# A change to a kernel

A Trainium2 kernel in raw Bass. Each change is traced through the code before it is run; then its result is given, and at the end why.

## The inputs

From the reference program:

~~~python
D_MODEL = 2048
BATCH = 1
SEQ = 512
DEPTH = 1
N_MIXERS = 4
N_SWA = (DEPTH + 3) // N_MIXERS
N_RWKV = (DEPTH + 2) // N_MIXERS
N_MLSTM = (DEPTH + 1) // N_MIXERS
N_FOX = DEPTH // N_MIXERS
SWA_HEAD_DIM = 64
SWA_HEADS = D_MODEL // SWA_HEAD_DIM
SWA_KV_HEADS = SWA_HEADS // 8
SWA_GROUP = SWA_HEADS // SWA_KV_HEADS
SWA_WIDTH = SWA_HEADS * SWA_HEAD_DIM
SWA_KV_WIDTH = SWA_KV_HEADS * SWA_HEAD_DIM
SWA_IN = 2 * SWA_WIDTH + 2 * SWA_KV_WIDTH
SWA_WINDOW = 128
SWA_BLOCK = 128
REL_BUCKETS = 32
REL_MAX_DIST = 128
RWKV_HEAD_DIM = 64
RWKV_HEADS = D_MODEL // RWKV_HEAD_DIM
RWKV_DECAY_LORA = 96
RWKV_AAA_LORA = 96
RWKV_N_MIX = 6
MLSTM_HEADS = 8
MLSTM_V_DIM = D_MODEL // MLSTM_HEADS
MLSTM_QK_DIM = MLSTM_V_DIM // 2
MLSTM_QK_WIDTH = MLSTM_HEADS * MLSTM_QK_DIM
MLSTM_V_WIDTH = MLSTM_HEADS * MLSTM_V_DIM
MLSTM_IN = 2 * MLSTM_QK_WIDTH + 3 * MLSTM_V_WIDTH + 2 * MLSTM_HEADS
MLSTM_CHUNK = 128
FOX_HEAD_DIM = 64
FOX_HEADS = D_MODEL // FOX_HEAD_DIM
FOX_BLOCK = 128
def setup_inputs(seed=0):
    out = dict(first_inputs(seed))
    for name, value in second_inputs(seed + 1).items():
        if name != "x":
            out[name + "_2"] = value
    return out
def setup_inputs(seed=0):
    import zlib
    import numpy as np
    out = dict(_drawn_inputs(seed))
    spreads = {}
    factors = {'swa_norm': 4.499,
     'swa_q_gain': 8.0,
     'swa_k_gain': 8.0,
     'swa_sinks': 8.0,
     'norm_w_2': 3.905,
     'q_norm_w_2': 8.0,
     'k_norm_w_2': 7.46,
     'lambda_q1_2': 4.056,
     'lambda_k1_2': 2.952,
     'subln_w_2': 8.0}
    for name, (base, spread) in spreads.items():
        noise = np.random.default_rng([zlib.crc32(name.encode()), seed]).standard_normal(out[name].shape)
        drawn = base * np.exp(spread * noise) if base else spread * noise
        out[name] = __import__('jax').numpy.asarray(drawn.astype(out[name].dtype))
    for name, factor in factors.items():
        out[name] = (out[name] * factor).astype(out[name].dtype)
    return out
~~~

## The kernel

This version passes the check below. Parts that the changes do not touch are left out, as marked.

~~~python
import math
from contextlib import ExitStack
import numpy as np
import concourse.bass as bass
from concourse import mybir
P = 128
TOK = 512
META = 16
ALL = META + TOK
D = 2048
KC = D // P
NB = TOK // P
QTR = KC // 4
POINTS = 8
HEADS, KV, HD = 32, 4, 64
SWA_K = HEADS * HD
SWA_V = SWA_K + KV * HD
SWA_GATE = SWA_V + KV * HD
UNITS = 4
BUCKETS, MAX_DIST = 32, 128
REL_COLS = 3 * P - 1
REL_PITCH = 4 * P
# ... lines 23 to 39 left out
def shape_constants():
    f = np.float32
    eye = np.eye(P, dtype=f)
    head_ones = np.kron(np.eye(2), np.ones((HD, HD))).astype(f)
# ... lines 44 to 46 left out
    before = (k < m).astype(f)
# ... lines 48 to 69 left out
def build(nc, x, rel_bias, norm1, w_in1, q_gain1, k_gain1, sinks, w_out1, meta, norm2, w_in2, q_gain2, k_gain2,
          lq1, lk1, lq2, lk2, subln, w_out2, c_mats, c_rope, c_causal, c_strict, c_rel, rel_rows, x1, out):
    with ExitStack() as ctx:
        def sb(name, shape, dt=F32, scope=ctx):
            return scope.enter_context(nc.sbuf_tensor(name, shape, dt))
# ... lines 75 to 78 left out
        raw = sb("raw", [P, 2, KC, P])
# ... lines 80 to 84 left out
        ident, head_ones, ones, before = (mats[:, i, :] for i in range(4))
        gnorm = sb("gnorm", [P, 2, KC])
        row_eps = sb("row_eps", [P, NB])
        gains = sb("gains", [P, 6])
        ssq = sb("ssq", [P, 2, NB + 1])
        rstd = sb("rstd", [P, 2, NB + 1])
        eps = sb("eps", [P, 2])
        chain_raw = sb("chain_raw", [P, ALL])
# ... lines 93 to 95 left out
        chain_sq = sb("chain_sq", [P, ALL])
        chain_rs = sb("chain_rs", [P, ALL])
# ... lines 98 to 103 left out
        kd_h = sb("kd_h", [P, 2, TOK], F32R, scope=shared)
        shared.close()
        lk_l = sb("lk_l", [P, TOK], F32R)
        later_h = sb("later_h", [P, TOK], F32R)
        one = ExitStack()
# ... lines 109 to 118 stand in the diff
        kh2 = sb("kh2", [P, KV, TOK], F32R, scope=one)
        kl2 = sb("kl2", [P, KV, TOK], F32R, scope=one)
        v2 = sb("v2", [P, KV, NB, 2, HD], scope=one)
        qn = sb("qn", [P, TOK], scope=one)
        qs = sb("qs", [P, 2, TOK], F32R, scope=one)
        sg1 = sb("sg1", [P, TOK], scope=one)
        pT1 = sb("pT1", [P, 2, 4 * P], scope=one)
        st1 = sb("st1", [P, 8, 8], scope=one)
        rq = sb("rq", [P, 2, 2 * NB], scope=one)
# ... lines 128 to 130 left out
        one.close()
# ... lines 132 to 170 left out
        G = ps("G", [P, 4, TOK])
        S = ps("S", [P, 2, TOK])
        T = ps("T", [P, TOK])
        O = ps("O", [P, TOK])
        raw_in = [sem(f"raw_in{i}") for i in range(2)]
# ... lines 176 to 186 left out
        rel_mm, rel_ok, rel_out = sem("rel_mm"), sem("rel_ok"), sem("rel_out")
        sink_ok, sinku_ok, bias_in = sem("sink_ok"), sem("sinku_ok"), [sem(f"bias_in{i}") for i in range(2)]
        kv_raw, kv_stat, kv_ln, kv_rs, kv_n, kv_t, kv_v, kv_hi, kv_lo = (
            sem(n) for n in ("kv_raw", "kv_stat", "kv_ln", "kv_rs", "kv_n", "kv_t", "kv_v", "kv_hi", "kv_lo"))
        kv_ev = sem("kv_ev")
# ... lines 192 to 217 left out
        b_z, b_abs, b_e, b_ln, b_sp, b_lk, b_c, b_a, b_pv, b_zero, b_sum, b_kh, b_kl, b_lh, b_ll, b_out = (
            sem("b_" + n) for n in ("z", "abs", "e", "ln", "sp", "lk", "c", "a", "pv", "zero", "sum", "kh", "kl", "lh", "ll",
# ... lines 220 to 222 left out
        def after(eng, s, value):
            if not isinstance(value, int) or value > 0:
                eng.wait_ge(s, value)
        w1_v = w_in1.rearrange("(c p) n -> p c n", p=P)
# ... lines 227 to 260 left out
        def _(sp):
            def weights(tile, slot, w_v, col):
                for part, s in enumerate((raw_in[slot], raw_late[slot])):
                    c = slice(part * KC // 2, part * KC // 2 + KC // 2)
                    after(sp, w_lo, 4 * (tile - 2) + 2 * part + 2)
                    sp.dma_start(raw[:, slot, c, :], w_v[:, c, ds(col, P)]).then_inc(s, 16)
            sp.dma_start(mats[:, :, :], c_mats.rearrange("k p m -> p k m")).then_inc(mats_in, 16)
            def x_columns(t):
# ... lines 269 to 277 stand in the diff
                x_columns(t)
            for g in range(1, KV):
                kv_weights(g)
            def unit_loads(i, g):
                u = 4 * i + g
                weights(T_UNIT + 2 * u, 0, w1_v, P * (4 * g + i))
                weights(T_UNIT + 2 * u + 1, 1, w1_v, SWA_GATE + P * (4 * g + i))
            for g in range(KV):
                unit_loads(0, g)
            for i in range(1, UNITS):
                for g in range(KV):
# ... lines 289 to 300 left out
            def x_tile(c, i, half):
                if isinstance(c, int) and c == 0:
                    sp.wait_ge(a_out, 8 * UNITS)
# ... lines 304 to 306 left out
            def x1_store(c, half):
                sp.wait_ge(x1_sum, c + 1)
                sp.dma_start(x1_v[:, ds(c, 1), :].rearrange("p a n -> p (a n)"),
                             mixed[:, ds(c, 1), :].rearrange("p a n -> p (a n)")).then_inc(x1_out, 16)
            def x1_tile(c, i, half):
                if isinstance(c, int) and c == 0:
                    sp.wait_ge(d_out, N2)
                    sp.wait_ge(b_out, N2)
# ... lines 315 to 317 left out
            def out_store(c, half):
                sp.wait_ge(y_sum, c + 1)
# ... lines 320 to 335 left out
            sp.wait_ge(x1_out, 16 * KC)
# ... lines 337 to 339 left out
            for half in range(2):
                sp.wait_ge(y_out[half], 16 * (KC // 2))
        @block.gpsimd
        def _(pool):
            for col, g in enumerate((q_gain1, k_gain1, q_gain2, k_gain2)):
                for half in range(2):
                    pool.dma_start(gains[HD * half:HD * half + HD, col:col + 1],
                                   g.rearrange("(p a) -> p a", a=1)).then_inc(c_in, 16)
            pool.dma_start(gains[:, 4:5], subln.rearrange("(p a) -> p a", a=1)).then_inc(c_in, 16)
            pool.dma_start(sink[:, 1, :], sinks.rearrange("(a n) -> a n", a=1).broadcast_to([P, HEADS])).then_inc(c_in, 16)
            pool.dma_start(relw[:, :], rel_bias).then_inc(c_in, 16)
            pool.dma_start(relc[:, :, :], c_rel.rearrange("k p m -> p k m")).then_inc(c_in, 16)
            def bias_rows(i, g):
                after(pool, a_neg, 8 * (4 * i + g - 1))
                pool.dma_start(bias[:, g % 2, :, :],
# ... lines 355 to 365 stand in the diff
                after(pool, a_es, 8 * (u - 1))
# ... lines 367 to 377 stand in the diff
            pool.dma_start(strict, c_strict.rearrange("k p m -> p k m")).then_inc(m_in, 16)
            for n, v in enumerate((lq1, lk1, lq2, lk2)):
                pool.dma_start(lamv[:, n, :], v.rearrange("(a n) -> a n", a=1).broadcast_to([P, HD])).then_inc(m_in, 16)
            pool.dma_start(rope[:, :, :], c_rope.rearrange("k p m -> p k m")).then_inc(c2_in, 16)
            pool.dma_start(causal[:, :], c_causal).then_inc(c2_in, 16)
            def sb_query_weights(h):
                after(pool, w_lo, 4 * (T_HEAD + 8 * h + SBQ - 2) + 4)
                pool.dma_start(raw[:, 0, :, :], w2_v[:, :, ds(P * h, P)]).then_inc(sbq_in, 16)
# ... lines 386 to 389 left out
        def _(pe):
            def product(dst, slot, k, cols, last, chunk_done):
                for n, (w, v) in enumerate(((wh, xh), (wh, xl), (wl, xh))):
# ... lines 393 to 426 left out
            pe.transpose(T[:, 0:2 * KC], gain_rows, ident[0:2 * KC, 0:2 * KC]).then_inc(gain_t, 1)
            for c in range(4):
                x_transpose_in(c)
            def first_factors():
                pe.wait_ge(diag_ok, NB)
                for t in range(NB):
                    mm = pe.matmul(O[:, P * t:P * t + P], ones, diag[:, t, :], start=True, stop=True)
                mm.then_inc(rs1_mm, 1)
# ... lines 435 to 448 stand in the diff
            for g in range(KV):
# ... lines 450 to 459 stand in the diff
            def swa_stat(u):
                after(pe, q_sq, u + 1)
                after(pe, a_pT, 4 * u)
                for j in range(NB):
                    mm = pe.matmul(G[:, 2, 2 * j:2 * j + 2], chain_sq[:, P * j:P * j + P], head_ones[:, 0:P:HD],
                                   start=True, stop=True)
                mm.then_inc(q_stat, 1)
            def swa_scores(u, g, j):
                a, width = (0, P) if j == 0 else (P * (j - 1), 2 * P)
                if j == 0:
                    after(pe, q_lo, 2 * u + 2)
                    pe.wait_ge(kv_lo, 2 * KV)
                after(pe, a_ev, 4 * u + j - 1)
                for hh in range(2):
                    q_block = qs[:, hh, P * j:P * j + P]
                    dst = S[:, j % 2, 2 * P * hh:2 * P * hh + width]
                    pe.matmul(dst, q_block, kh2[:, g, a:a + width], start=True, stop=False)
                    mm = pe.matmul(dst, q_block, kl2[:, g, a:a + width], start=False, stop=True)
# ... lines 478 to 487 left out
            def swa_values(u, g, j):
                after(pe, a_pT, 4 * u + j + 1)
                if j == 0:
                    pe.wait_ge(kv_v, KV)
# ... lines 492 to 494 left out
                dst = (G[:, 3, :] if j >= 2 else O[:, :])[:, 2 * P * (j % 2):2 * P * (j % 2) + 2 * P]
                blocks = [0] if j == 0 else [j - 1, j]
                for s, b in enumerate(blocks):
                    mm = pe.matmul(dst, v2[:, g, b, :, :].rearrange("p a n -> p (a n)"),
# ... lines 499 to 507 left out
                    swa_scores(u, g, SWA_S[m])
                if m in SWA_PV:
                    swa_values(u, g, SWA_PV[m])
            def swa_window(i, g, attend):
                u, gp = 4 * i + g, window(i, g)[1]
# ... lines 513 to 520 stand in the diff
                after(pe, q_sq, u)
                gemm(T_UNIT + 2 * u, 0, [G[:, 0, :]], PLAIN, query_step)
                if isinstance(u, int) and u == 0:
                    pe.wait_ge(kv_ln, 2)
                after(pe, g_ev, u)
                gemm(T_UNIT + 2 * u + 1, 1, [G[:, 1, :]], PLAIN, lambda p: swa_step(u, g, p))
            for g in range(KV):
                swa_window(0, g, attend=g > 0)
            for i in range(1, UNITS):
                for g in range(KV):
                    swa_window(i, g, attend=True)
            for m in range(8, 16):
                swa_step(4 * UNITS - 1, 3, m)
            def x_transpose(c, half):
                after(pe, r_in[half], 8 * (c - half) + 16)
                after(pe, r_col, c)
                src = chain_sq if half else chain_raw
# ... lines 538 to 540 left out
            def meta_transpose():
                pe.wait_ge(meta_rows, 1)
                pe.wait_ge(a_out, 8 * UNITS)
# ... lines 544 to 546 left out
            def out1_tile(i, half, last=False):
                c = 2 * i + half
                first = isinstance(c, int) and c == 0
                if first:
                    pe.wait_ge(q_lo, 2 * 4 * UNITS)
                    pe.wait_ge(q_sq, 4 * UNITS)
                    pe.wait_ge(g_ev, 4 * UNITS)
                    pe.wait_ge(a_pT, 4 * 4 * UNITS)
# ... lines 555 to 606 left out
            def value_rows(two, count, first, rest):
                after(pe, v_raw, count)
                for t in range(NB):
                    pe.transpose(G[:, two[0], P * t:P * t + P], chain_raw[:, first + P * t:first + P * t + P], ident)
                pe.transpose(G[0:META, two[1], 0:P], chain_raw[:, rest:rest + META], ident).then_inc(v_t, 1)
# ... lines 612 to 621 left out
            def df_step(h, m):
# ... lines 623 to 668 left out
                if m == 27:
                    after(pe, d_sq, h + 1)
                    pe.matmul(T[:, :], ones, chain_sq[:, 0:TOK], start=True, stop=True).then_inc(d_stat, 1)
# ... lines 672 to 712 left out
            def head(h, attend):
                for ti, (name, _, two, with_meta) in enumerate(TILES2):
# ... lines 715 to 721 left out
                    def at_point(p, ti=ti):
# ... lines 723 to 730 left out
                        elif attend:
# ... lines 732 to 741 left out
            with pe.Fori(1, N2) as h:
                head(h, attend=True)
            for m in range(32):
                sb_step(N2 - 1, m)
            out2_block()
# ... lines 747 to 758 stand in the diff
                return raw_in[slot], loads[slot] + 16 * (i + 1)
            def head_loaded(h, ti):
                if ti == SBQ:
                    return sbq_in, 16 * (h + 1)
                if ti % 2:
                    return raw_in[1], HEAD_LOADS[1] + 64 * h + 16 * (ti // 2 + 1)
                return raw_in[0], HEAD_LOADS[0] + 48 * h + 16 * (ti // 2 + (ti < SBQ))
            def split(pair, slot, quarter, loaded):
                if quarter == 2 and loaded[0] is raw_in[slot] and len(loaded) == 2:
                    act.wait_ge(raw_late[slot], loaded[1] - KV_LOADS)
# ... lines 769 to 772 left out
                A(wh[:, slot, q, :], raw[:, slot, q, :], ACT.Copy).then_inc(w_hi, 1)
            def row_sum(t):
                A(kh2[:, :, :].rearrange("p a b -> p (a b)"), rows[:, t, :], ACT.Square,
# ... lines 776 to 778 left out
            def x_hi_of(c):
                act.wait_ge(t_done, c + 1)
                A(xh[:, c, META:ALL], x_bank(c), ACT.Copy, scale=gnorm[:, 0, c:c + 1]).then_inc(x_hi, 1)
# ... lines 782 to 798 left out
            act.wait_ge(sq_act, 2)
            act.wait_ge(sq_dve, 2)
            A(rstd[:, 0, 0:NB], ssq[:, 0, 0:NB], ACT.Ln, bias=eps[:, 0:1], scale=1.0 / D).then_inc(rs_done, 1)
            act.wait_ge(rs_done, 1)
# ... lines 803 to 837 stand in the diff
                    A(qs[HD * hh:HD * hh + HD, hh, :], G[HD * hh:HD * hh + HD, 0, :], ACT.Copy).then_inc(q_hi, 1)
            def q_rstd(u):
                after(act, q_var, u + 1)
                A(rq[:, 1, :], rq[:, 0, :], ACT.Ln).then_inc(q_ln, 1)
                after(act, q_ln, u + 1)
                after(act, a_ev, 4 * u)
                A(rq[:, 1, :], rq[:, 1, :], ACT.Exp, scale=-0.5).then_inc(q_rs, 1)
            def swa_evict(u, j):
                width = P if j == 0 else 2 * P
# ... lines 847 to 853 stand in the diff
                    mm = A(p1[:, 2 * (j % 2) + hh, 0:width], S[:, j % 2, 2 * P * hh:2 * P * hh + width], ACT.Copy,
                           scale=rq[:, 1, n:n + 1])
                mm.then_inc(a_ev, 1)
            def swa_exp(u, g, j):
                width = P if j == 0 else 2 * P
                for hh in range(2):
# ... lines 860 to 862 left out
                    A(p, p, ACT.Exp, bias=st1[:, n, 0:1], scale=-1.0, accum_out=st1[:, n, 1:2]).then_inc(a_exp, 1)
                    after(act, sinku_ok, u + 1)
                    A(st1[:, n, 2:3], sink_u[:, g % 2, 1, hh:hh + 1], ACT.Exp, bias=st1[:, n, 0:1]).then_inc(a_es, 1)
            def swa_pT(u, j):
# ... lines 867 to 869 left out
                A(pT1[:, j % 2, 0:width], (G[:, 2, :] if j % 2 else T[:, :])[:, 0:width], ACT.Copy).then_inc(a_pT, 1)
            def gate_exp(u):
                after(act, g_ev, u + 1)
                after(act, g_ok, u)
                A(gate_e[:, :], gate_in[:, :], ACT.Exp, scale=-1.0).then_inc(g_act, 1)
                after(act, g_act, 3 * u + 1)
                A(gate_e[:, :], gate_e[:, :], ACT.Ln, bias=1.0).then_inc(g_act, 1)
            def gate_sigmoid(u):
                after(act, g_act, 3 * u + 2)
                A(gate_e[:, :], gate_e[:, :], ACT.Exp, scale=-1.0).then_inc(g_act, 1)
# ... lines 880 to 892 left out
                if m == 11:
                    gate_sigmoid(u)
            def swa_window(i, g, attend):
                u = 4 * i + g
# ... lines 897 to 908 stand in the diff
                    swa_step(u, g, m)
                    if m % 2 == 0:
                        split(T_UNIT // 2 + u + 1, 0, m // 2, unit_loaded(u + 1, 0))
            for g in range(KV):
                swa_window(0, g, attend=g > 0)
            for i in range(1, UNITS):
                for g in range(KV):
                    swa_window(i, g, attend=True)
            for m in range(8, 16):
                swa_step(4 * UNITS - 1, 3, m)
            def mixed_hi():
                for c in range(KC):
                    A(xh[:, c, META:ALL], mixed[:, c, :], ACT.Copy).then_inc(split_hi, 1)
            def x_column(c, half):
                after(act, r_t, c + 1)
                after(act, x1_sum, c - 1)
                A((gate_e if half else chain_rs)[:, 0:TOK], T[:, :], ACT.Copy).then_inc(r_col, 1)
# ... lines 926 to 930 left out
            def x1_hi(c):
                act.wait_ge(chunk_free, c + 1) if c < KC - 1 else act.wait_ge(tile_done, T_OUT1 + KC)
                act.wait_ge(x1_sum, c + 1)
                A(xh[:, c, META:ALL], mixed[:, c, :], ACT.Copy, scale=gnorm[:, 1, c:c + 1]).then_inc(x_hi, 1)
# ... lines 935 to 949 left out
            def meta_rstd():
                act.wait_ge(m_ssq, 1)
                r = rstd[0:META, 1, 0:1]
                A(r, ssq[0:META, 1, 2:3], ACT.Ln, bias=eps[0:META, 0:1], scale=1.0 / D).then_inc(m_rs, 1)
                act.wait_ge(m_rs, 1)
                A(r, r, ACT.Exp, scale=-0.5).then_inc(m_rs, 1)
            def second_constants():
                act.wait_ge(lam_mid, 2)
                A(lam[:, 2:4], lam[:, 0:2], ACT.Exp).then_inc(lam_mid, 1)
                for n, m in enumerate((ident, strict[:, 0, :], strict[:, 1, :], strict[:, 2, :])):
                    A(exact[:, n, :], m, ACT.Copy).then_inc(exact_ok, 1)
            def meta_hi_part():
                act.wait_ge(meta_f, 1)
                A(xh[:, :, 0:META], later[:, 0:META * KC].rearrange("p (c m) -> p c m", c=KC), ACT.Copy).then_inc(meta_hi, 1)
            act.wait_ge(tile_done, T_OUT1)
            act.wait_ge(a_out, 8 * UNITS)
# ... lines 966 to 989 left out
            def finish(h, ti, p):
                name, _, two, _ = TILES2[ti]
                if name in ("dfq", "dfk"):
                    count = 2 * h + ti + 1
                    if p == 0:
# ... lines 995 to 998 left out
                        A(chain_sq[:, 0:width], chain_raw[:, 0:width], ACT.Square).then_inc(n_raw, 1)
                    if p == 3:
# ... lines 1001 to 1006 left out
                        A(chain_rs[:, 0:width], chain_rs[:, 0:width], ACT.Exp, scale=-0.5).then_inc(n_rs, 1)
# ... lines 1008 to 1014 left out
                if name in ("dfv", "sbv"):
                    n = 1 if name == "dfv" else 2
                    if p == 2:
# ... lines 1018 to 1024 left out
                        A(meta_v[:, :], G[0:META, two[1], 0:P], ACT.Copy).then_inc(used[name], 1)
                if name in ("dfg", "sbg") and p == 0:
# ... lines 1027 to 1029 left out
                    A(gate_e[:, :], (dsg if name == "dfg" else ssg)[:, :], ACT.Exp, scale=-1.0).then_inc(e_gate, 1)
                    after(act, e_gate, 3 * n + 1)
                    A(gate_e[:, :], gate_e[:, :], ACT.Ln, bias=1.0).then_inc(e_gate, 1)
                    after(act, e_gate, 3 * n + 2)
                    A(gate_e[:, :], gate_e[:, :], ACT.Exp, scale=-1.0).then_inc(e_gate, 1)
            def df_split(h, p):
                if p == 3:
                    after(act, used["dfq"], h + 1)
                    after(act, used["dfk"], h + 1)
                    for c in range(2):
                        lo, hi = HD * c, HD * c + HD
                        A(qd[lo:hi, c, :], dfq[lo:hi, :], ACT.Copy).then_inc(df_hi, 1)
                if p in (4, 5):
                    after(act, b_c, 5 * h)
                    c = p - 4
                    lo, hi = HD * c, HD * c + HD
                    for to in (lo, HD - lo):
                        A(kd_h[to:to + HD, c, :], dfk[lo:hi, META:ALL], ACT.Copy).then_inc(df_hi, 1)
                if p == 6:
                    after(act, d_sm, h)
                    for c in range(2):
                        lo, hi = HD * c, HD * c + HD
# ... lines 1052 to 1084 left out
            def sb_step(h, m):
                if m in SB_Z:
# ... lines 1087 to 1096 left out
                    A(e, e, ACT.Exp, scale=-1.0).then_inc(b_e, 1)
                    after(act, b_e, 5 * h + n + 1)
                    A(e, e, ACT.Ln, bias=1.0).then_inc(b_ln, 1)
# ... lines 1100 to 1108 left out
                if m in SB_SPLIT:
# ... lines 1110 to 1113 left out
                    A(lk_h[0:size, 0:TOK - q], work[0:size, n % 2, 0:TOK - q], ACT.Copy).then_inc(b_kh, 1)
                if m in SB_LATER:
# ... lines 1116 to 1118 left out
                    A(later_h[:, q:TOK], later[:, q:TOK], ACT.Copy).then_inc(b_lh, 1)
            def head(h, attend):
                for ti in range(len(TILES2)):
                    for p in range(POINTS):
# ... lines 1123 to 1132 left out
                        if isinstance(h, int) and h == 0 and ti == 0 and p == 7:
                            act.wait_ge(n2_stat, 1)
                            A(rs2[:, META:ALL], O[:, :], ACT.Ln, bias=eps[:, 0:1], scale=1.0 / D).then_inc(n2_rs, 1)
                            act.wait_ge(n2_rs, 1)
                            A(rs2[:, META:ALL], rs2[:, META:ALL], ACT.Exp, scale=-0.5).then_inc(n2_rs, 1)
# ... lines 1138 to 1143 left out
            def out2_copy(c, i, half):
                after(act, y_t, c + 1)
                after(act, y_out[half], 16 * i)
                A((gate_raw if half else gate_e)[:, :], T[:, :], ACT.Copy).then_inc(y_sum, 1)
# ... lines 1148 to 1168 left out
        def _(dve):
            V = nc.vector
            def split(pair, slot, quarter):
                dve.wait_ge(w_hi, 4 * (2 * pair + slot) + quarter + 1)
                q = slice(QTR * quarter, QTR * quarter + QTR)
                V.tensor_tensor(wl[:, slot, q, :], raw[:, slot, q, :], wh[:, slot, q, :].bitcast(F32),
                                ALU.subtract).then_inc(w_lo, 1)
            V.memset(ssq[:, :, :], 1.0)
            V.memset(eps[:, 0:1], EPS)
            V.memset(eps[:, 1:2], SUBLN_EPS).then_inc(sets_ok, 1)
            def row_sum(t):
                V.tensor_tensor_reduce(kl2[:, :, :].rearrange("p a b -> p (a b)"), rows[:, t, :], rows[:, t, :], 1.0, 0.0,
                                       ALU.mult, ALU.add, ssq[:, 0, t:t + 1]).then_inc(sq_dve, 1)
            def x_bank(c):
                return S[:, c % 2, :] if c % 4 < 2 else G[:, c % 4, :]
            def x_lo_of(c):
                dve.wait_ge(x_hi, c + 1)
                V.scalar_tensor_tensor(out=xl[:, c, META:ALL], in0=x_bank(c), scalar=gnorm[:, 0, c:c + 1],
                                       in1=xh[:, c, META:ALL].bitcast(F32), op0=ALU.mult,
                                       op1=ALU.subtract).then_inc(x_lo, 1)
            dve.wait_ge(gain_t, 1)
            V.tensor_copy(gnorm[:, :, :].rearrange("p n c -> p (n c)"), T[:, 0:2 * KC]).then_inc(gain_ok, 1)
# ... lines 1191 to 1203 left out
            for t in range(NB):
                V.tensor_scalar(diag[:, t, :], ident, rstd[:, 0, t:t + 1], None, ALU.mult).then_inc(diag_ok, 1)
            V.tensor_scalar(row_eps[:, :], ssq[:, 0, 0:NB], EPS / D, EPS * EPS, ALU.mult, ALU.add)
            dve.wait_ge(c_in, 16 * 12)
            V.tensor_tensor(gains[:, 1:2], gains[:, 1:2], gains[:, 0:1], ALU.mult)
            V.tensor_scalar(gains[:, 2:3], gains[:, 2:3], HD ** -0.5, None, ALU.mult)
            V.tensor_scalar(gains[:, 4:5], gains[:, 4:5], 1.0 - LAM_INIT, None, ALU.mult)
            V.tensor_scalar(sink[:, 0, :], sink[:, 1, :], -1.0, None, ALU.mult).then_inc(sink_ok, 1)
            dve.wait_ge(rel_mm, 1)
            V.scalar_tensor_tensor(out=relb[:, :], in0=T[0:HEADS, 0:REL_COLS], scalar=HD ** 0.5, in1=relc[:, 1, :],
                                   op0=ALU.mult, op1=ALU.add).then_inc(rel_ok, 1)
# ... lines 1215 to 1244 stand in the diff
                width = P if j == 0 else 2 * P
                if j == 0:
                    after(dve, bias_in[g % 2], 16 * (2 * i + g // 2 + 1))
                    after(dve, sinku_ok, u + 1)
                after(dve, a_ev, 4 * u + j + 1)
                for hh in range(2):
                    n = 2 * j + hh
                    p = p1[:, 2 * (j % 2) + hh, 0:width]
                    V.tensor_tensor_reduce(p, p, bias[:, g % 2, hh, 2 * P - width:2 * P], -HD ** -0.5,
                                           sink_u[:, g % 2, 0, hh:hh + 1], ALU.add, ALU.min,
                                           st1[:, n, 0:1]).then_inc(a_neg, 1)
            def swa_scale(u, j):
                width = P if j == 0 else 2 * P
                for hh in range(2):
# ... lines 1259 to 1265 left out
                    V.tensor_scalar(p, p, st1[:, n, 4:5], None, ALU.mult).then_inc(a_p, 1)
            def swa_out(i, u, g, half):
# ... lines 1268 to 1270 left out
                for hh in range(2):
                    lo, hi = HD * hh, HD * hh + HD
# ... lines 1273 to 1279 left out
            def gate_finish(u):
                after(dve, g_act, 3 * u + 3)
                after(dve, a_out, 2 * u)
                V.tensor_tensor(sg1[:, :], gate_in[:, :], gate_e[:, :], ALU.mult).then_inc(g_ok, 1)
            def gate_evict(u):
                after(dve, tile_done, T_UNIT + 2 * u + 2)
                after(dve, g_ok, u)
                V.tensor_tensor(gate_in[:, :], G[:, 1, :], rs1[:, :], ALU.mult).then_inc(g_ev, 1)
            def swa_step(i, u, g, m):
                if m == 0:
                    for hh in range(2):
                        lo, hi = HD * hh, HD * hh + HD
                        after(dve, q_hi, 2 * u + 1 + hh)
                        V.tensor_tensor(qs[HD - lo:P - lo, hh, :], G[lo:hi, 0, :], qs[lo:hi, hh, :].bitcast(F32),
                                        ALU.subtract).then_inc(q_lo, 1)
                if m == 2:
# ... lines 1296 to 1298 left out
                    V.scalar_tensor_tensor(out=of(rq[:, 0, :]), in0=of(G[:, 2, 0:2 * NB]), scalar=1.0 / HD,
                                           in1=row_eps[:, :].rearrange("p (j a) -> p j a", a=1).broadcast_to([P, NB, 2]),
                                           op0=ALU.mult, op1=ALU.add).then_inc(q_var, 1)
# ... lines 1302 to 1311 left out
            def swa_window(i, g, attend):
                u = 4 * i + g
                ip, gp = window(i, g)
                for m in range(8):
                    if attend:
                        swa_step(ip, u - 1, gp, 8 + m)
# ... lines 1318 to 1325 stand in the diff
                    swa_step(i, u, g, m)
                    if m % 2 == 0:
                        split(T_UNIT // 2 + u + 1, 0, m // 2)
            for g in range(KV):
                swa_window(0, g, attend=g > 0)
            for i in range(1, UNITS):
                for g in range(KV):
                    swa_window(i, g, attend=True)
            for m in range(8, 16):
                swa_step(UNITS - 1, 4 * UNITS - 1, 3, m)
            def mixed_lo(base):
                for c in range(KC):
                    dve.wait_ge(split_hi, base + c + 1)
                    V.tensor_tensor(xl[:, c, META:ALL], mixed[:, c, :], xh[:, c, META:ALL].bitcast(F32),
                                    ALU.subtract).then_inc(split_lo, 1)
            def x1_add(c, half):
# ... lines 1342 to 1345 left out
                V.tensor_tensor(mixed[:, ds(c, 1), :].rearrange("p a n -> p (a n)"), G[:, half, :],
                                (gate_e if half else chain_rs)[:, 0:TOK], ALU.add).then_inc(x1_sum, 1)
# ... lines 1348 to 1355 left out
            def x1_lo(c):
                dve.wait_ge(x_hi, KC + c + 1)
                V.scalar_tensor_tensor(out=xl[:, c, META:ALL], in0=mixed[:, c, :], scalar=gnorm[:, 1, c:c + 1],
                                       in1=xh[:, c, META:ALL].bitcast(F32), op0=ALU.mult,
                                       op1=ALU.subtract).then_inc(x_lo, 1)
# ... lines 1361 to 1367 left out
            def meta_scale():
# ... lines 1369 to 1371 left out
                V.tensor_scalar(metar, metar, rstd[0:META, 1, 0:1], None, ALU.mult).then_inc(meta_rows, 1)
                V.memset(rs2[:, 0:META], 1.0)
            def lambda_of():
                for n in range(2):
                    V.tensor_tensor_reduce(lamv[:, 2 * n, :], lamv[:, 2 * n, :], lamv[:, 2 * n + 1, :], 1.0, 0.0,
                                           ALU.mult, ALU.add, lam[:, n:n + 1]).then_inc(lam_mid, 1)
            def lambda_done():
                dve.wait_ge(lam_mid, 3)
                V.scalar_tensor_tensor(out=lam[:, 4:5], in0=lam[:, 3:4], scalar=LAM_INIT, in1=lam[:, 2:3],
                                       op0=ALU.subtract, op1=ALU.subtract).then_inc(lam_ok, 1)
            def meta_columns():
                dve.wait_ge(meta_t, 1)
                meta_cols = later[:, 0:META * KC].rearrange("p (c m) -> p c m", c=KC)
                V.tensor_tensor(meta_cols, O[:, 0:META * KC].rearrange("p (c m) -> p c m", c=KC),
                                gnorm[:, 1, :].rearrange("p (c a) -> p c a", a=1).broadcast_to([P, KC, META]),
                                ALU.mult).then_inc(meta_f, 1)
            def meta_low():
                meta_cols = later[:, 0:META * KC].rearrange("p (c m) -> p c m", c=KC)
                dve.wait_ge(meta_hi, 1)
                V.tensor_tensor(xl[:, :, 0:META], meta_cols, xh[:, :, 0:META].bitcast(F32), ALU.subtract).then_inc(meta_lo, 1)
# ... lines 1392 to 1421 left out
            def finish(h, ti, p):
                name, _, two, _ = TILES2[ti]
                if name in ("dfq", "dfk"):
# ... lines 1425 to 1432 left out
                    if p == 4:
                        after(dve, n_rs, count)
                        V.scalar_tensor_tensor(out=buf[:, :], in0=chain_raw[:, 0:width], scalar=gains[:, 2 + ti:3 + ti],
                                               in1=chain_rs[:, 0:width], op0=ALU.mult, op1=ALU.mult).then_inc(n_kn, 1)
                    if p == 7:
                        after(dve, n_rot, 64 * count)
                        V.tensor_tensor(chain_sq[:, 0:width], chain_rs[:, 0:width], rope[:, 1, ALL - width:ALL],
                                        ALU.mult).then_inc(n_mid, 1)
                        V.tensor_tensor(buf[:, :], buf[:, :], rope[:, 0, ALL - width:ALL], ALU.mult).then_inc(n_mid, 1)
                        after(dve, n_mid, 2 * count)
                        V.tensor_tensor(buf[:, :], buf[:, :], chain_sq[:, 0:width], ALU.add).then_inc(used[name], 1)
# ... lines 1444 to 1466 left out
            def df_split(h, p):
                if p == 4:
                    for c in range(2):
                        lo, hi = HD * c, HD * c + HD
# ... lines 1471 to 1473 left out
                if p in (5, 6):
                    c = p - 5
                    lo, hi = HD * c, HD * c + HD
# ... lines 1477 to 1480 left out
                if p == 7:
                    for c in range(2):
                        lo, hi = HD * c, HD * c + HD
# ... lines 1484 to 1636 left out
    args.append(nc.dram_tensor("rel_rows", (HEADS * P + 1, REL_PITCH), F32, kind="Internal").ap())
# ... lines 1638 to 1642 left out
~~~

## The check

Each version is built for the chip and then run in the instruction-level simulator with its race detector on. The run must end, and the outputs must be finite and agree with the reference within bounds. A version can fail by a data race, a semaphore race, a deadlock, NaN or inf, wrong values, a read of memory that it has not written, or a refusal by the build. The simulator fills memory that was never written with NaN and refuses most reads of bytes that still belong to an earlier tile.

## Change 1, to the kernel above

~~~diff
--- before.py
+++ after.py
@@ -109,10 +109,9 @@
         rel = ExitStack()
         relw = sb("relw", [BUCKETS, HEADS], scope=rel)
         relc = sb("relc", [BUCKETS, 2, REL_COLS], scope=rel)
-        relb = sb("relb", [HEADS, REL_COLS], scope=rel)
         rel.close()
         p1 = sb("p1", [P, 4, 2 * P], scope=one)
-        rel_end = sb("rel_end", [P, 160], scope=one)
+        relb = sb("relb", [HEADS, REL_COLS], scope=one)
         sink = sb("sink", [P, 2, HEADS], scope=one)
         sink_u = sb("sink_u", [P, 2, 2, 2], scope=one)
         bias = sb("bias", [P, 2, 2, 2 * P], scope=one)
@@ -269,9 +268,7 @@
                 sp.dma_start(rows[:, :, TOK * t:TOK * t + TOK], x_v[:, :, TOK * t:TOK * t + TOK]).then_inc(x_in[t], 16)
             def kv_weights(g):
                 after(sp, w_lo, 4 * (g - 2) + 4)
-                for half, col in enumerate((SWA_K, SWA_V)):
-                    sp.dma_start(raw[:, g % 2, :, HD * half:HD * half + HD],
-                                 w1_v[:, :, col + HD * g:col + HD * g + HD]).then_inc(raw_in[g % 2], 16)
+                sp.dma_start(raw[:, g % 2, :, :], w1_v[:, :, SWA_K + P * g:SWA_K + P * g + P]).then_inc(raw_in[g % 2], 16)
             x_columns(0)
             kv_weights(0)
             for t in range(1, NB):
@@ -355,11 +352,19 @@
                                rel_rows[ds((8 * g + 2 * i) * P, 2 * P), P - 1:3 * P - 1]
                                .rearrange("(h p) c -> p h c", p=P)).then_inc(bias_in[g % 2], 16)
             pool.wait_ge(rel_ok, 1)
-            pool.dma_start(bass.AP(tensor=rel_rows.tensor, offset=0,
-                                   ap=[[P * REL_PITCH, HEADS], [REL_PITCH + 1, P], [1, REL_COLS]]),
-                           relb[:, :].rearrange("h (a n) -> h a n", a=1).broadcast_to([HEADS, P, REL_COLS])).then_inc(rel_out, 16)
-            pool.wait_ge(rel_out, 16)
-            bias_rows(0, 0)
+            def bias_write(i, g):
+                h = 8 * g + 2 * i
+                pool.dma_start(bass.AP(tensor=rel_rows.tensor, offset=h * P * REL_PITCH,
+                                       ap=[[P * REL_PITCH, 2], [REL_PITCH + 1, P], [1, REL_COLS]]),
+                               relb[h:h + 2, :].rearrange("h (a n) -> h a n", a=1)
+                               .broadcast_to([2, P, REL_COLS])).then_inc(rel_out, 16)
+            def bias_of(i, g):
+                pool.wait_ge(rel_out, 16 * (4 * i + g + 1))
+                bias_rows(i, g)
+                if (i, g) != (UNITS - 1, KV - 1):
+                    bias_write(*((i, g + 1) if g + 1 < KV else (i + 1, 0)))
+            bias_write(0, 0)
+            bias_of(0, 0)
             pool.wait_ge(sink_ok, 1)
             def sinks_of(i, g):
                 u = 4 * i + g
@@ -367,11 +372,11 @@
                 pool.tensor_copy(sink_u[:, g % 2, :, :], sink[:, :, ds(8 * g + 2 * i, 2)]).then_inc(sinku_ok, 1)
             for g in range(KV):
                 if g:
-                    bias_rows(0, g)
+                    bias_of(0, g)
                 sinks_of(0, g)
             for i in range(1, UNITS):
                 for g in range(KV):
-                    bias_rows(i, g)
+                    bias_of(i, g)
                     sinks_of(i, g)
             pool.wait_ge(a_out, 8 * UNITS)
             pool.dma_start(metar[:, :], meta).then_inc(m_in, 16)
@@ -435,14 +440,15 @@
                 pe.wait_ge(c_in, 16 * 12)
                 pe.wait_ge(gain_ok, 1)
                 pe.matmul(T[0:HEADS, 0:REL_COLS], relw[:, :], relc[:, 0, :], start=True, stop=True).then_inc(rel_mm, 1)
-            def kv_stat_of(g):
-                pe.wait_ge(kv_raw, g + 1)
-                pe.matmul(G[:, g, :], head_ones, chain_sq[:, 0:TOK], start=True, stop=True).then_inc(kv_stat, 1)
-            def kv_transpose(g):
-                if g:
-                    pe.wait_ge(kv_v, g)
+            def key_stat(c):
+                pe.wait_ge(kv_raw, c + 1)
+                pe.matmul(G[:, c, :], head_ones, chain_sq[:, 0:TOK], start=True, stop=True).then_inc(kv_stat, 1)
+            def value_transpose(g):
+                pe.wait_ge(kv_ev, g + 1)
+                if g == KV // 2:
+                    pe.wait_ge(rel_ok, 1)
                 else:
-                    pe.wait_ge(rel_ok, 1)
+                    pe.wait_ge(kv_v, 2)
                 for t in range(NB):
                     mm = pe.transpose(T[:, P * t:P * t + P], chain_raw[:, P * t:P * t + P], ident)
                 mm.then_inc(kv_t, 1)
@@ -450,10 +456,10 @@
                 def at_point(p, g=g):
                     if g == 1 and p == 3:
                         first_factors()
-                    if g and p == 5:
-                        kv_stat_of(g - 1)
-                    if g and p == 6:
-                        kv_transpose(g - 1)
+                    if 0 < g <= KV // 2 and p == 5:
+                        key_stat(g - 1)
+                    if g > KV // 2 and p == 5:
+                        value_transpose(g - 1)
                 if g == 1:
                     pe.wait_ge(x_lo, KC)
                 gemm(T_KV + g, g % 2, [G[:, g, :]], PLAIN, at_point, next_chunk if g == 0 else None)
@@ -513,8 +519,8 @@
                 def query_step(p):
                     if attend:
                         swa_step(u - 1, gp, 8 + p)
-                    elif p in (5, 6):
-                        (kv_stat_of if p == 5 else kv_transpose)(KV - 1)
+                    elif p == 5:
+                        value_transpose(KV - 1)
                 if isinstance(u, int) and u < 2:
                     pe.wait_ge(kv_ln, u + 1)
                 after(pe, q_lo, 2 * u)
@@ -747,12 +753,12 @@
         @block.scalar
         def _(act):
             A = nc.scalar.activation
-            KV_LOADS = 2 * 16 * (KV // 2)
+            KV_LOADS = 16 * (KV // 2)
             OUT1_LOADS = (KV_LOADS + 16 * 4 * UNITS, KV_LOADS + 16 * 4 * UNITS)
             HEAD_LOADS = tuple(n + 16 * (KC // 2) for n in OUT1_LOADS)
             OUT2_LOADS = (HEAD_LOADS[0] + 3 * 16 * N2, HEAD_LOADS[1] + 4 * 16 * N2)
             def kv_loaded(g):
-                return (raw_in[g % 2], 32 * (g // 2 + 1), "whole") if g < KV else unit_loaded(0, 0)
+                return (raw_in[g % 2], 16 * (g // 2 + 1), "whole") if g < KV else unit_loaded(0, 0)
             def unit_loaded(u, half):
                 return raw_in[half], KV_LOADS + 16 * (u + 1)
             def out_loaded(loads, i, slot):
@@ -803,35 +809,35 @@
             A(rstd[:, 0, 0:NB], rstd[:, 0, 0:NB], ACT.Exp, scale=-0.5).then_inc(rs_done, 1)
             act.wait_ge(rs1_mm, 1)
             A(rs1[:, :], O[:, :], ACT.Copy).then_inc(rs1_ok, 1)
-            def kv_chain(g):
-                act.wait_ge(kv_ev, g + 1)
-                after(act, kv_t, g)
+            def key_square(c):
+                act.wait_ge(kv_ev, c + 1)
                 A(chain_sq[:, 0:TOK], chain_raw[:, 0:TOK], ACT.Square).then_inc(kv_raw, 1)
-            def kv_rstd(g):
-                act.wait_ge(kv_stat, g + 1)
-                A(chain_rs[:, 0:TOK], G[:, g, :], ACT.Ln, bias=eps[:, 0:1], scale=1.0 / HD).then_inc(kv_ln, 1)
-                act.wait_ge(kv_ln, g + 1)
+            def key_rstd(c):
+                act.wait_ge(kv_stat, c + 1)
+                A(chain_rs[:, 0:TOK], G[:, c, :], ACT.Ln, bias=eps[:, 0:1], scale=1.0 / HD).then_inc(kv_ln, 1)
+                act.wait_ge(kv_ln, c + 1)
                 A(chain_rs[:, 0:TOK], chain_rs[:, 0:TOK], ACT.Exp, scale=-0.5).then_inc(kv_rs, 1)
-            def kv_split(g):
-                act.wait_ge(kv_n, g + 1)
-                for half in range(2):
-                    A(kh2[HD * half:HD * half + HD, g, :], qn[0:HD, :], ACT.Copy).then_inc(kv_hi, 1)
+            def key_split(c):
+                act.wait_ge(kv_n, c + 1)
+                for a in range(2):
+                    for half in (a, 1 - a):
+                        A(kh2[HD * half:HD * half + HD, 2 * c + a, :], qn[HD * a:HD * a + HD, :], ACT.Copy).then_inc(kv_hi, 1)
             for g in range(1, KV):
                 for m in range(POINTS):
-                    if m == 4:
-                        kv_chain(g - 1)
-                    if m == 6:
-                        kv_rstd(g - 1)
+                    if m == 4 and g <= KV // 2:
+                        key_square(g - 1)
+                    if m == 6 and g <= KV // 2:
+                        key_rstd(g - 1)
                     if m % 2 == 0:
                         split((g + 1) // 2, (g + 1) % 2, m // 2, kv_loaded(g + 1))
-                    if m == 7:
-                        kv_split(g - 1)
+                    if m == 7 and g <= KV // 2:
+                        key_split(g - 1)
             def q_split(u):
                 after(act, tile_done, T_UNIT + 2 * u + 1)
                 after(act, a_s, 4 * u)
                 if isinstance(u, int) and u == 0:
                     act.wait_ge(rs1_mm, 1)
-                act.wait_ge(kv_stat, KV)
+                act.wait_ge(kv_stat, KV // 2)
                 after(act, q_stat, u)
                 A(chain_sq[:, 0:TOK], G[:, 0, :], ACT.Square).then_inc(q_sq, 1)
                 for hh in range(2):
@@ -847,7 +853,7 @@
                 after(act, a_s, 4 * u + j + 1)
                 after(act, q_rs, u + 1)
                 if isinstance(u, int) and u == 0:
-                    act.wait_ge(rel_out, 16)
+                    act.wait_ge(rel_ok, 1)
                 after(act, a_t, 4 * u + j - 1)
                 for hh in range(2):
                     n = 2 * j + hh
@@ -897,12 +903,6 @@
                 for m in range(8):
                     if attend:
                         swa_step(u - 1, window(i, g)[1], 8 + m)
-                    elif m == 4:
-                        kv_chain(KV - 1)
-                    elif m == 6:
-                        kv_rstd(KV - 1)
-                    elif m == 7:
-                        kv_split(KV - 1)
                     if m % 2 == 0:
                         split(T_UNIT // 2 + u, 1, m // 2, unit_loaded(u, 1))
                 for m in range(8):
@@ -1215,30 +1215,39 @@
             def kv_evict(g):
                 dve.wait_ge(tile_done, g + 1)
                 dve.wait_ge(rs1_ok, 1)
-                after(dve, kv_t, g)
-                after(dve, kv_n, g)
+                if 0 < g <= KV // 2:
+                    dve.wait_ge(kv_n, g)
+                elif g:
+                    dve.wait_ge(kv_t, g - KV // 2)
                 V.tensor_tensor(chain_raw[:, 0:TOK], G[:, g, :], rs1[:, :], ALU.mult).then_inc(kv_ev, 1)
-            def kv_finish(g):
-                dve.wait_ge(kv_rs, g + 1)
-                if g:
-                    dve.wait_ge(kv_lo, 2 * g)
-                V.scalar_tensor_tensor(out=qn[0:HD, :], in0=chain_raw[0:HD, 0:TOK], scalar=gains[0:HD, 1:2],
-                                       in1=chain_rs[0:HD, 0:TOK], op0=ALU.mult, op1=ALU.mult).then_inc(kv_n, 1)
-                dve.wait_ge(kv_t, g + 1)
-                V.tensor_copy(v2[:, g, :, :, :], T[:, :].rearrange("p (t a n) -> p t a n", t=NB, a=2)[:, :, 1:2, :]
-                              .broadcast_to([P, NB, 2, HD])).then_inc(kv_v, 1)
-            def kv_split(g):
-                for half in range(2):
-                    dve.wait_ge(kv_hi, 2 * g + 1 + half)
-                    V.tensor_tensor(kl2[HD * half:HD * half + HD, g, :], qn[0:HD, :], kh2[0:HD, g, :].bitcast(F32),
-                                    ALU.subtract).then_inc(kv_lo, 1)
+            def key_finish(c):
+                dve.wait_ge(kv_rs, c + 1)
+                if c:
+                    dve.wait_ge(kv_lo, 4 * c)
+                V.scalar_tensor_tensor(out=qn[:, :], in0=chain_raw[:, 0:TOK], scalar=gains[:, 1:2],
+                                       in1=chain_rs[:, 0:TOK], op0=ALU.mult, op1=ALU.mult).then_inc(kv_n, 1)
+            def key_split(c):
+                for a in range(2):
+                    g, lo, hi = 2 * c + a, HD * a, HD * a + HD
+                    for half in range(2):
+                        dve.wait_ge(kv_hi, 2 * g + 1 + half)
+                        V.tensor_tensor(kl2[HD * half:HD * half + HD, g, :], qn[lo:hi, :], kh2[lo:hi, g, :].bitcast(F32),
+                                        ALU.subtract).then_inc(kv_lo, 1)
+            def value_rows(v):
+                dve.wait_ge(kv_t, v + 1)
+                for a in range(2):
+                    V.tensor_copy(v2[:, 2 * v + a, :, :, :], T[:, :].rearrange("p (t a n) -> p t a n", t=NB, a=2)[:, :, a:a + 1, :]
+                                  .broadcast_to([P, NB, 2, HD])).then_inc(kv_v, 1)
             for g in range(1, KV):
                 for m in range(POINTS):
                     if m == 3:
                         kv_evict(g - 1)
                     if m == 7:
-                        kv_finish(g - 1)
-                        kv_split(g - 1)
+                        if g <= KV // 2:
+                            key_finish(g - 1)
+                            key_split(g - 1)
+                        else:
+                            value_rows(0)
                     if m % 2 == 0:
                         split((g + 1) // 2, (g + 1) % 2, m // 2)
             def swa_bias(i, u, g, j):
@@ -1318,8 +1327,7 @@
                     elif m == 3:
                         kv_evict(KV - 1)
                     elif m == 7:
-                        kv_finish(KV - 1)
-                        kv_split(KV - 1)
+                        value_rows(1)
                     if m % 2 == 0:
                         split(T_UNIT // 2 + u, 1, m // 2)
                 for m in range(8):
~~~

### Trace

1. The diff, in order:
- SBUF: `relb` moves from scope `rel` to scope `one`, after `p1`; `rel_end` goes.
- SP: `kv_weights` issues one 128-column load per tile into `raw[:, g % 2]`, `raw_in` +16 instead of +32.
- Pool: the whole `rel_rows` write becomes 16 writes of two heads; `rel_out` counts to 256; `bias_of` replaces `bias_rows` in the loops.
- PE: `key_stat(c)` for tiles 0, 1 (G banks 0, 1); `value_transpose(g)` for tiles 2, 3 (bank T).
- ACT: `KV_LOADS` 64 to 32, `kv_loaded` 32 to 16 per load; key chain for c = 0, 1 only; `q_split` waits `kv_stat` 2; `swa_evict` waits `rel_ok` for `rel_out`; key work leaves window 0.
- DVE: new waits in `kv_evict`; `key_finish`, `key_split`, `value_rows` on `chain_raw`, `qn`, `kl2`, `v2`.

2. Scope `rel`. `relw` takes 128 B and `relc` 2*383*4 = 3064 B, 3192 in all, under `p1` (4*256*4 = 4096 B). Can `p1` overwrite them too early? Their readers are the `rel_mm` matmul and the DVE op that signals `rel_ok`; that op waited for `rel_mm`. ACT now has `act.wait_ge(rel_ok, 1)` before its first `p1` write. Both readers are finished by then. `relb` (1532 B) replaces 640 B, a growth near 0.9 KiB. It no longer shares bytes with `p1`, so late reads by Pool are safe from `p1`. What stands over `one` in the omitted allocations cannot be formed into a total.

3. Do second-phase tensors overlay `relb` while a write DMA still reads it? The last write is `bias_write(3, 3)`, issued in `bias_of(3, 2)`. `bias_of(3, 3)` waits `rel_out` 16*16 = 256 before its bias load; `swa_bias` of unit 15 waits `bias_in`, and `a_out` of that unit follows from it. Phase two starts from `a_out` 32. Ordered.

4. `rel_out` by hand. `bias_write(0,0)` gives 16; `bias_of(0,0)` waits 16, loads, issues write (0,1). `bias_of(0,1)` waits 32 and issues (0,2). `bias_of(0,3)` waits 64 and issues (1,0). `bias_of(3,3)` waits 256 and issues none. Can a partial count of a second DMA meet a wait? The Trainium skill's DMA page warns of two DMAs in flight on one semaphore; here the next write is issued only after the full count of the previous one, so one is in flight.

5. DRAM addresses. A write for h covers `h*65536 + p*513 + 0..382`; the last is 127*513+382 = 65533, inside the head's 65536. The read of row p, columns 127..382, is `p*512 + c = p*513 + (c-p)` with c-p from 0 to 382, all written. Both use h = 8g+2i; maximum 30, so `relb[30:32]` is in range. Write (0,1) at heads 8, 9 overlaps load (0,0) at heads 0, 1 in time but not in bytes. The source keeps partitions in dim 0 and broadcasts by a zero step, which is allowed in a source. Each write has 2*128 runs of 1532 B, far below the descriptor limit.

6. Weight columns. Tile 0 starts at SWA_K, 1 at SWA_K+128, 2 at SWA_K+256 = SWA_V, 3 at SWA_V+128. So K0K1, K2K3, V0V1, V2V3.

7. Load counts. Slot 0 gets tiles 0, 2: 16, 32. `kv_loaded(2)` is 32. The first unit load reaches 48, and `unit_loaded(0,0)` = 32+16 = 48. The quarter-2 wait `loaded[1] - KV_LOADS` = 16 matches `raw_late`. Out and head counts derive from `KV_LOADS`. `kv_weights(2)` waits `w_lo` 4 and `kv_weights(3)` 8, so neither slot has two loads racing.

8. Key chain, c = 0: DVE evicts G0 (`kv_ev` 1), ACT squares (`kv_raw` 1), PE writes G0 (`kv_stat` 1), ACT Ln and Exp (`kv_rs` 1), DVE writes all of `qn` (`kv_n` 1). `head_ones` is two 64-blocks, so each head gets its own sum; `gains` column 1 was loaded in both halves and multiplied over all partitions. c = 1: ACT overwrites `chain_sq` after its own wait on `kv_stat` 1. `qn` is rewritten after `kv_lo` 4, and DVE had already waited `kv_hi` 4, so ACT's reads are over.

9. Key split. Is `kh2[lo:hi, g]` written when DVE reads it? For a = 1 ACT writes half 1 first, `for half in (a, 1 - a)`. DVE waits `kv_hi` 2g+1; for g = 1 that is 3, the increment of exactly that write at partitions 64..127. g = 3 gives 7 likewise. Both inputs start at the same partition (0/0 or 64/64), so the quadrant hazard of the Trainium skill's vector page does not arise. `kv_lo` ends at 8 = `2 * KV`, the wait in `swa_scores`.

10. `chain_raw` reuse. Evict(1) waits `kv_n` 1, evict(2) `kv_n` 2: ACT's square precedes `kv_rs`, which precedes each. Evict(3) waits `kv_t` 1, after PE's transposes of tile 2. `value_transpose(3)` waits `kv_ev` 4.

11. T. Before `value_transpose(2)` PE waits `rel_ok`, so the bias table has been read. Before (3) it waits `kv_v` 2, both copies of `value_rows(0)`. `T` viewed (t a n) with `a:a+1` gives V head a; v = 0 fills groups 0, 1 and v = 1 fills 2, 3. `kv_v` ends at 4 = KV. Could an attention transpose into T overtake `value_rows(1)`? Its wait stands in omitted lines; its data comes from the DVE scale, later on the FIFO DVE queue than `value_rows(1)` at window 0, m = 7, so the data dependency closes it.

12. G banks. Unit 0 writes G0 after `kv_ln` 1 and G1 after `kv_ln` 2; unit 1 waits 2, which is also the final count. G2 (`swa_stat`) and G3 (`swa_values`) once needed later `kv_ln` values; now their only readers are evict(2) and evict(3), and PE itself waited `kv_ev` 3 and 4 in `value_transpose`. ACT rewrites `chain_sq` in `q_split` after `kv_stat` 2, the full count.

13. Cycle search. g = 3: PE p = 5 needs DVE m = 3; DVE m = 7 needs PE p = 5. Window 0: DVE m = 3 needs `tile_done` 4 and `kv_t` 1; PE p = 5 needs `kv_ev` 4 and `kv_v` 2 (DVE g = 3, m = 7, earlier); DVE m = 7 needs `kv_t` 2. ACT needs nothing from the value path. g = 1: ACT m = 6, DVE m = 7, ACT m = 7 and DVE `key_split` alternate forwards. No cycle appears.

14. Weighing. No printed line yields a fault. The riskiest new access is the DVE read of `kh2[64:128, g]`, closed by `for half in (a, 1 - a)` with `dve.wait_ge(kv_hi, 2 * g + 1 + half)`; next is the late read of `relb`, closed by `rel_out` 256. What remains is the unseen allocation around `one` and any unseen wait on an old count. The forecast is a pass.

Verdict before the run: it passes the check (chance of passing: 88 in 100).

### Result

The version passed the check. It also gave the right result on a Trainium2 chip.

## Why change 1 passed

A near version failed with a data race:

~~~text
RaceCondition: Single-core race (core 0)
READ(kh2) without proper synchronization with prior op WRITE(kh2) which is Activation instruction #42, but this READ is only synchronized with Activation instructions through #41.
Prior Instruction I-6416 : ACT Activation out=[dt.float32r@kh2_set+131584:[[2048, 64], [1, 512]]] in=[dt.float32@qn_set+32768:[[512, 64], [1, 512]], 0, 1, 0] func=ActivationFunctionType.Copy  update:S[kv_hi]++1
Current Instruction I-9038 : DVE TensorTensor wait:S[kv_hi]>=3 out=[dt.float32r@kl2_set+512:[[2048, 64], [1, 512]]] in=[dt.float32@qn_set+32768:[[512, 64], [1, 512]], dt.float32@kh2_set+131584:[[2048, 64], [1, 512]]] op=AluOpType.subtract  update:S[kv_lo]++1
~~~

From that version to this one:

~~~diff
--- before.py
+++ after.py
@@ -821,5 +821,5 @@
                 act.wait_ge(kv_n, c + 1)
                 for a in range(2):
-                    for half in range(2):
+                    for half in (a, 1 - a):
                         A(kh2[HD * half:HD * half + HD, 2 * c + a, :], qn[HD * a:HD * a + HD, :], ACT.Copy).then_inc(kv_hi, 1)
             for g in range(1, KV):
~~~

For head `a = 1` of each key pair, DVE reads `kh2[lo:hi, g, :]` at partitions 64..127 for both subtractions. Its first wait is `dve.wait_ge(kv_hi, 2 * g + 1 + half)`, which is 3 for `g = 1`, `half = 0`. ACT therefore has to write partitions 64..127 by its third increment at the latest. `for half in (a, 1 - a)` does that: for `a = 1` the write to `kh2[64:128, 1]` comes first and makes `kv_hi` 3.

The near version used `for half in range(2)`. Its third increment then belonged to partitions 0..63, and the upper half came with the fourth. The message shows this pair: the ACT Copy writes `kh2_set+131584`, and the DVE TensorTensor reads the same address after `S[kv_hi]>=3`. 131584 is 64*2048 + 512, partition 64 of group 1. The wait covers ACT instructions through #41, while the write is #42. Group 3 has the same shape with value 7 (likely, since the message names only group 1).

The deciding rule comes from the code's counts and the message: where nothing else orders the two, the awaited value must include the increment of the write that is read, or of a later compute instruction of the same engine.

The trace in hindsight. The forecast was right, and step 9 decided it by matching `kv_hi` 3 and 7 to the writes of partitions 64..127. Step 12 says of G2 and G3 "now their only readers are evict(2) and evict(3)"; `x_bank` also reads them for x columns, closed by `pe.wait_ge(x_lo, KC)`. Step 13 says "ACT needs nothing from the value path"; `q_split(0)` waits for `tile_done` 5, which PE reaches after `value_transpose(3)`. That wait comes after ACT's first window loop, and no cycle follows. The attention part of step 11 rested on left-out waits, and step 2 left the space total open; the pass settles that the build fits and that the checker saw no race in this version.

To carry over. When one source half feeds copies to both partition halves and a consumer reads back only one copy, match each awaited count to the increment of that copy, for every value of the loop index, and not just to the number of copies made.
